# A change to a kernel

A Trainium2 kernel in Tile for eight cores. Each change is traced through the code before it is run; then its result is given, and at the end why.

## The inputs

From the reference program:

~~~python
D_MODEL = 1024
BATCH = 1
SEQ = 256
DEPTH = 1
D_RNN = 1024
RG_BLOCKS = 4
RG_BW = D_RNN // RG_BLOCKS
CONV_W = 4
RG_C = 8.0
N_HEADS = 16
N_KV = 4
HEAD_DIM = 64
HPG = N_HEADS // N_KV
CMP_LEN = 32
CMP_STRIDE = 16
CMP_HID = 256
SEL_LEN = 64
SEL_TOPN = 16
WINDOW = 512
Q_BLK = 64
D_FF = -(-8 * D_MODEL // (3 * 256)) * 256
EPS = 1e-6
FORCE_SCORE = 1e6
Q_W = N_HEADS * HEAD_DIM
KV_W = N_KV * HEAD_DIM
IN_SPLITS = (D_RNN, D_RNN, Q_W, KV_W, KV_W, KV_W, KV_W, KV_W, KV_W, 3 * N_HEADS, 2 * D_MODEL)
D_IN = sum(IN_SPLITS)
kernel_name = "hawk_nsa_parallel_gated_hybrid"
_drawn_inputs = setup_float32
def setup_float32(seed: int = 0) -> dict:
    key = jax.random.key(0)
    ks = jax.random.split(key, 32)
    f32 = jnp.float32
    L = DEPTH
    def nrm(k, shape, fan_in):
        return jax.random.normal(k, shape, f32) * (fan_in ** -0.5)
    a0 = jax.random.uniform(ks[8], (L, D_RNN), f32, 0.9, 0.999)
    return {
        "x": jax.random.normal(ks[0], (BATCH, SEQ, D_MODEL), f32),
        "norm1": 1.0 + 0.02 * jax.random.normal(ks[1], (L, D_MODEL), f32),
        "w_in": nrm(ks[2], (L, D_MODEL, D_IN), D_MODEL),
        "conv_w": nrm(ks[3], (L, CONV_W, D_RNN), CONV_W),
        "conv_b": 0.01 * jax.random.normal(ks[4], (L, D_RNN), f32),
        "rg_wa": nrm(ks[5], (L, RG_BLOCKS, RG_BW, RG_BW), RG_BW),
        "rg_ba": 0.01 * jax.random.normal(ks[6], (L, D_RNN), f32),
        "rg_wi": nrm(ks[7], (L, RG_BLOCKS, RG_BW, RG_BW), RG_BW),
        "rg_bi": 0.01 * jax.random.normal(ks[9], (L, D_RNN), f32),
        "rg_lambda": jnp.log(a0) - jnp.log1p(-a0),
        "q_norm": 1.0 + 0.02 * jax.random.normal(ks[10], (L, HEAD_DIM), f32),
        "k_norm": 1.0 + 0.02 * jax.random.normal(ks[11], (L, 3, HEAD_DIM), f32),
        "cmp_pos_k": 0.02 * jax.random.normal(ks[12], (L, CMP_LEN, HEAD_DIM), f32),
        "cmp_pos_v": 0.02 * jax.random.normal(ks[13], (L, CMP_LEN, HEAD_DIM), f32),
        "cmp_k_w1": nrm(ks[14], (L, CMP_LEN * HEAD_DIM, CMP_HID), CMP_LEN * HEAD_DIM),
        "cmp_k_w2": nrm(ks[15], (L, CMP_HID, HEAD_DIM), CMP_HID),
        "cmp_v_w1": nrm(ks[16], (L, CMP_LEN * HEAD_DIM, CMP_HID), CMP_LEN * HEAD_DIM),
        "cmp_v_w2": nrm(ks[17], (L, CMP_HID, HEAD_DIM), CMP_HID),
        "w_rg_out": nrm(ks[18], (L, D_RNN, D_MODEL), D_RNN),
        "w_nsa_out": nrm(ks[19], (L, Q_W, D_MODEL), Q_W),
        "w_o": nrm(ks[20], (L, D_MODEL, D_MODEL), D_MODEL),
        "norm2": 1.0 + 0.02 * jax.random.normal(ks[21], (L, D_MODEL), f32),
        "w_gate": nrm(ks[22], (L, D_MODEL, D_FF), D_MODEL),
        "w_up": nrm(ks[23], (L, D_MODEL, D_FF), D_MODEL),
        "w_down": nrm(ks[24], (L, D_FF, D_MODEL), D_FF),
    }
def setup_float32(seed=0):
    import zlib
    import numpy as np
    out = dict(_drawn_inputs(seed))
    spreads = {}
    factors = {'norm1': 6.776,
     'conv_b': 7.174,
     'rg_ba': 38.505,
     'rg_bi': 34.521,
     'q_norm': 8.0,
     'k_norm': 8.0,
     'cmp_pos_k': 41.208,
     'cmp_pos_v': 64.0,
     'norm2': 13.037}
    for name, (base, spread) in spreads.items():
        noise = np.random.default_rng([zlib.crc32(name.encode()), seed]).standard_normal(out[name].shape)
        drawn = base * np.exp(spread * noise) if base else spread * noise
        out[name] = __import__('jax').numpy.asarray(drawn.astype(out[name].dtype))
    for name, factor in factors.items():
        out[name] = (out[name] * factor).astype(out[name].dtype)
    return out
def setup_inputs():
    return {k: jnp.asarray(v).astype(jnp.bfloat16) for k, v in setup_float32(0).items()}
~~~

## The kernel

This version passes the check below. Parts that the changes do not touch are left out, as marked.

~~~python
import contextlib
import concourse.bass as bass
from concourse import mybir
from concourse.masks import make_identity
F32 = mybir.dt.float32
BF = mybir.dt.bfloat16
ALU = mybir.AluOpType
ACTF = mybir.ActivationFunctionType
AX = mybir.AxisListType
C8 = ("core_a", "core_b", "hbm")
C4 = ("core_a", "core_b")
GROUPS = [list(range(8))]
# ... lines 13 to 27 left out
def kernel(tc, ins, outs):
    nc = tc.nc
    V, S, G, T, SP = nc.vector, nc.scalar, nc.gpsimd, nc.tensor, nc.sync
    x, w_in, out = ins["x"], ins["w_in"][0], outs[0]
    with (
        tc.sbuf_pool(name="cst", bufs=1) as cst,
# ... lines 34 to 41 left out
    ):
# ... lines 43 to 48 left out
        prow1 = cst.tile([8, 128], BF, name="prow1")
        prowA = cst.tile([12, 128], BF, name="prowA")
        prowB = cst.tile([36, 128], BF, name="prowB")
        prow2 = cst.tile([8, 128], BF, name="prow2")
        lamc = cst.tile([128, 1], BF, name="lamc")
        SP.dma_start(out=xin[:, 0], in_=x[0, 0:128])
        S.dma_start(out=xin[:, 1], in_=x[0, 128:256])
        S.dma_start(out=prow1[:], in_=ins["norm1"][0].rearrange("(k p) -> k p", p=128))
        S.dma_start(out=lamc[:], in_=ins["rg_lambda"][0].rearrange("(p o) -> p o", o=1))
        sp_pid = SP.snap(SP.partition_id())
        sp_grp = SP.snap(sp_pid // 2)
        ident = cst.tile([128, 128], BF, name="ident")
        make_identity(nc, ident[:])
        one1 = cst.tile([128, 2], F32, name="one1")
        V.memset(one1[:], 1.0)
        V.memset(prowB[:], 0.0)
        ones = cst.tile([128, 128], BF, name="ones")
        V.memset(ones[:], 1.0)
        wz = cst.tile([128, 512], BF, name="wz")
        V.memset(wz[:], 0.0)
        def preload(func, after, name):
            d = cst.tile([128, 1], F32, name=name)
            S.activation(out=d[:], in_=after, func=func, scale=0.0, bias=1.0)
# ... lines 72 to 75 left out
        preload(ACTF.Softplus, one1[:, 0:1], "dm0")
        for dst, src in ((prowA[0:8, :], ins["conv_w"][0].rearrange("w (h p) -> (w h) p", p=128)),
# ... lines 78 to 82 left out
            G.dma_start(out=dst, in_=src)
        wi = w_in.rearrange("(k p) n -> p k n", p=128)
        w_q = wts.tile([128, 8, 128], BF, name="w_q")
        w_nat = wts.tile([128, 8, 304], BF, name="w_nat")
        w_rx = wts.tile([128, 8, 256], BF, name="w_rx")
        w_ry = wts.tile([128, 8, 128], BF, name="w_ry")
        w_kv = wts.tile([128, 8, 3, 64], BF, name="w_kv")
        w_mg = wts.tile([128, 8, 2, 128], BF, name="w_mg")
        KV0 = 3072
        w_c1 = wts.tile([128, 2, 16, 256], BF, name="w_c1")
        w_c2 = wts.tile([128, 2, 2, 64], BF, name="w_c2")
        w_a = wts.tile([128, 2, 2, 128], BF, name="w_a")
        w_ro = wts.tile([128, 1024], BF, name="w_ro")
        w_no = wts.tile([128, 1024], BF, name="w_no")
        SP.dma_start(out=w_q[:], in_=wi[:, :, bass.ds(sp_pid * 128 + 2048, 128)])
        SP.dma_start(out=w_rx[:], in_=wi[:, :, bass.ds(sp_grp * 256, 256)])
        SP.dma_start(out=w_a[:, 0], in_=ins["rg_wa"][0, 0].rearrange("(k p) n -> p k n", p=128))
        SP.dma_start(out=w_a[:, 1], in_=ins["rg_wi"][0, 0].rearrange("(k p) n -> p k n", p=128))
        for dst, src in ((0, 2), (1, 4), (2, 3), (3, 5)):
            SP.dma_start(out=w_nat[:, :, dst * 64:(dst + 1) * 64],
                         in_=wi[:, :, bass.ds(sp_grp * 64 + (KV0 + src * 256), 64)])
        SP.dma_start(out=w_nat[:, :, 256:304], in_=wi[:, :, 4608:4656])
        for m in range(2):
            SP.dma_start(out=w_kv[:, :, m, :], in_=wi[:, :, bass.ds(sp_grp * 64 + (KV0 + m * 256), 64)])
        SP.dma_start(out=w_c1[:, 0], in_=ins["cmp_k_w1"][0].rearrange("(j p) h -> p j h", p=128))
        SP.dma_start(out=w_c2[:, 0], in_=ins["cmp_k_w2"][0].rearrange("(j p) h -> p j h", p=128))
# ... lines 109 to 118 stand in the diff
        w_o = wts.tile([128, 8, 1024], BF, name="w_o")
        SP.dma_start(out=w_o[:, 0:4], in_=ins["w_o"][0, 0:512].rearrange("(k p) n -> p k n", p=128))
        SP.dma_start(out=w_o[:, 4:8], in_=ins["w_o"][0, 512:1024].rearrange("(k p) n -> p k n", p=128))
        w_g = wts.tile([128, 8, 352], BF, name="w_g")
        SP.dma_start(out=w_g[:], in_=ins["w_gate"][0].rearrange("(k p) n -> p k n", p=128))
        w_u = wts.tile([128, 8, 352], BF, name="w_u")
        SP.dma_start(out=w_u[:], in_=ins["w_up"][0].rearrange("(k p) n -> p k n", p=128))
        w_d = wts.tile([128, 3, 1024], BF, name="w_d")
        SP.dma_start(out=w_d[:, 0:2, :], in_=ins["w_down"][0, 0:256].rearrange("(k p) n -> p k n", p=128))
        SP.dma_start(out=w_d[0:96, 2, :], in_=ins["w_down"][0, 256:352])
        mhalf = cst.tile([128, 8], F32, name="mhalf")
        V.memset(mhalf[:], -0.5)
        qz = act.tile([128, 4, 256], BF, name="qz")
        V.memset(qz[:], 0.0)
        perm = cst.tile([128, 128], BF, name="perm")
        V.tensor_copy(perm[:, 0:64], ident[:, 64:128])
        V.tensor_copy(perm[:, 64:128], ident[:, 0:64])
        bones = cst.tile([128, 2], BF, name="bones")
        V.memset(bones[:], 0.0)
        V.memset(bones[0:64, 0:1], 1.0)
        V.memset(bones[64:128, 1:2], 1.0)
        mask = cst.tile([128, 128], BF, name="mask")
# ... lines 141 to 145 left out
        cb = ps([128, 512], name="cb", tag="c")
        warm(4)
        par1 = cst.tile([128, 8], F32, name="par1")
        ssx = act.tile([128, 2], F32, name="ssx")
        sq = tmp.tile([128, 1024], BF, name="sq")
        S.activation(out=sq[:], in_=xin[:, 0, :], func=ACTF.Square, accum_out=ssx[:, 0:1])
        pTs = [ps([128, 2, 256], BF, name="pT", tag=t) for t in "sssr"]
        def x_trans(i):
            for k in range(8):
                T.transpose(pTs[k // 2][:, k % 2, i * 128:(i + 1) * 128], xin[:, i, k * 128:(k + 1) * 128], ident[:])
        def pT(k):
            return pTs[k // 2][:, k % 2, :]
        x_trans(0)
        pps1 = ps([128, 8], BF, name="pps1")
        T.transpose(pps1[:], prow1[:], ident[0:8, 0:8])
        x_trans(1)
        sq = tmp.tile([128, 1024], BF, name="sq")
        V.tensor_tensor_reduce(out=sq[:], in0=xin[:, 1, :], in1=xin[:, 1, :], scale=1.0, scalar=0.0,
                               op0=ALU.mult, op1=ALU.add, accum_out=ssx[:, 1:2])
        V.tensor_copy(par1[:], pps1[:])
        V.tensor_scalar(out=ssx[:], in0=ssx[:], scalar1=1.0 / 1024, scalar2=1e-6, op0=ALU.mult, op1=ALU.add)
        rsx = act.tile([128, 2], F32, name="rsx")
        G.tensor_tensor(out=rsx[:], in0=ssx[:], in1=mhalf[:, 0:2], op=ALU.pow)
# ... lines 169 to 182 stand in the diff
        pq = ps([128, 256], name="pq")
        for a in range(4):
# ... lines 185 to 196 stand in the diff
        parB = cst.tile([128, 36], F32, name="parB")
        gk = cst.tile([128, 2], F32, name="gk")
        hb = cst.tile([128, 2], F32, name="hb")
# ... lines 200 to 212 stand in the diff
        def params_a():
            T.matmul(pA, lhsT=prowA[:], rhs=ident[0:12, 0:12], start=True, stop=True)
            V.tensor_copy(parA[:], pA)
            V.tensor_scalar(out=sp4[:, 0:1], in0=sp[:], scalar1=4.0, scalar2=None, op0=ALU.mult)
            V.tensor_scalar(out=sp4[:, 1:2], in0=sp[:], scalar1=-4.0, scalar2=None, op0=ALU.mult)
            V.tensor_scalar(out=hb[:], in0=parA[:, 10:12], scalar1=0.5, scalar2=None, op0=ALU.mult)
# ... lines 219 to 233 stand in the diff
            S.copy(Rb[:], pR)
        qsq = act.tile([128, 256], BF, name="qsq")
        def q_ev():
            V.tensor_copy(qz[0:64, 0, :], pq[0:64, :])
            V.tensor_copy(qz[64:128, 3, :], pq[64:128, :])
        rq = act.tile([128, 2, 2], F32, name="rq")
        rq0 = act.tile([128, 4], F32, name="rq0")
        def q_swap():
            pqs = ps([128, 256], name="pqs")
            T.matmul(pqs[:], lhsT=perm[:], rhs=qz[:, 0, :], start=True, stop=False)
            T.matmul(pqs[:], lhsT=perm[:], rhs=qz[:, 3, :], start=False, stop=True)
            V.tensor_copy(qz[64:128, 1, :], pqs[64:128, :])
            S.copy(qz[0:64, 2, :], pqs[0:64, :])
        def q_rms():
            prq = ps([128, 4], name="prq")
            for i in range(2):
                T.matmul(prq[:, 2 * i:2 * i + 2], lhsT=qsq[:, i * 128:(i + 1) * 128], rhs=bones[:], start=True, stop=True)
            for i in range(2):
                V.tensor_scalar(out=rq0[:, 2 * i:2 * i + 2], in0=prq[:, 2 * i:2 * i + 2], scalar1=1.0 / 64,
                                scalar2=eqk[:, i:i + 1], op0=ALU.mult, op1=ALU.add)
        kT = act.tile([128, 256], BF, name="kT")
        vN = act.tile([128, 2, 128], BF, name="vN")
        gth = act.tile([128, 2, 48], F32, name="gth")
        ssk = act.tile([128, 4], F32, name="ssk")
        rk = act.tile([128, 4], F32, name="rk")
        gt = act.tile([128, 2, 3, 2], F32, name="gt")
        pns = []
# ... lines 261 to 269 stand in the diff
            kk = tmp.tile([128, 128], F32, name="kk")
            V.tensor_copy(kk[:], p[:, 0:128])
            for a in range(2):
                sk = tmp.tile([128, 64], BF, name="sk")
                V.tensor_tensor_reduce(out=sk[:], in0=kk[:, a * 64:(a + 1) * 64], in1=kk[:, a * 64:(a + 1) * 64], scale=1.0, scalar=0.0,
                                       op0=ALU.mult, op1=ALU.add, accum_out=ssk[:, 2 * i + a:2 * i + a + 1])
            kks.append(kk)
            V.tensor_scalar(out=ssk[:, 2 * i:2 * i + 2], in0=ssk[:, 2 * i:2 * i + 2], scalar1=1.0 / 64,
                            scalar2=eqk[:, i:i + 1], op0=ALU.mult, op1=ALU.add)
            V.tensor_scalar(out=vN[:, i, :], in0=p[:, 128:256], scalar1=rsx[:, i:i + 1], scalar2=None, op0=ALU.mult)
        def nat_g(i):
            S.activation(out=gth[:, i, :], in_=pns[i][:, 256:304], func=ACTF.Tanh, scale=hrs[:, i:i + 1])
        kks = []
        kns = []
        def k_norm(i):
            kn = tmp.tile([128, 128], BF, name="kn")
            for a in range(2):
                V.tensor_scalar(out=kn[:, a * 64:(a + 1) * 64], in0=kks[i][:, a * 64:(a + 1) * 64],
                                scalar1=rk[:, 2 * i + a:2 * i + a + 1], scalar2=None, op0=ALU.mult)
            kns.append(kn)
        def k_trans():
            pk = ps([128, 256], BF, name="pk", tag="s")
            for i in range(2):
                T.transpose(pk[:, i * 128:(i + 1) * 128], kns[i][:], ident[:])
            V.tensor_scalar(out=kT[:], in0=pk[:], scalar1=gk[:, 0:1], scalar2=None, op0=ALU.mult)
        def gates():
            for i in range(2):
                V.tensor_scalar(out=gt[:, i], in0=gth[:, i, :].rearrange("p (b h) -> p b h", b=3)[:, :, bass.ds(v_pid * 2, 2)],
                                scalar1=0.5, scalar2=0.5, op0=ALU.mult, op1=ALU.add)
# ... lines 299 to 307 left out
        def scores():
            s0 = ps([128, 4, 128], name="s0", tag="s")
            sps.append(s0)
            for c in range(4):
                T.matmul(s0[:, c, :], lhsT=qz[:, c, 0:128], rhs=kT[:, 0:128], start=True, stop=False)
                T.matmul(s0[:, c, :], lhsT=ident[:], rhs=mask[:], start=False, stop=True)
            for h in range(2):
                s = ps([128, 2, 256], name="s1", tag="s")
                sps.append(s)
                for a in range(2):
                    T.matmul(s[:, a, :], lhsT=qz[:, 2 * h + a, 128:256], rhs=kT[:], start=True, stop=False)
                    T.matmul(s[:, a, 128:256], lhsT=ident[:], rhs=mask[:], start=False, stop=True)
        def smax(i, h):
            V.reduce_max(out=mx[:, i, 2 * h:2 * h + (4 if i == 0 else 2)], in_=sps[i + h][:], axis=AX.X)
            for g in ((0, 1) if i == 0 else (h,)):
                V.tensor_scalar(out=nb[:, i, 2 * g:2 * g + 2], in0=mx[:, i, 2 * g:2 * g + 2], scalar1=rq[:, i, g:g + 1],
                                scalar2=-1.0, op0=ALU.mult, op1=ALU.mult)
        def sexp(i, h):
            for a in range(2):
# ... lines 327 to 329 left out
                S.activation(out=dst, in_=src, func=ACTF.Exp, scale=rq[:, i, h:h + 1], bias=nb[:, i, c:c + 1],
                             accum_out=sums[:, i, c:c + 1])
        def pscale(i, h):
# ... lines 333 to 335 left out
            V.tensor_tensor(out=rs[:, i, c0:c1].rearrange("p (h a) -> p h a", a=2), in0=rs[:, i, c0:c1].rearrange("p (h a) -> p h a", a=2),
                            in1=gt[:, i, 1:3, hs_[0]:hs_[-1] + 1].rearrange("p a h -> p h a"), op=ALU.mult)
# ... lines 338 to 340 left out
        def ptrans(i, h):
            if i == 0:
                pt0 = ps([128, 4, 128], BF, name="pt0", tag="s")
                for c in range(4):
                    T.transpose(pt0[:, c, :], P0[:, c, :], ident[:])
                V.tensor_copy(PT0[:], pt0[:])
            else:
                pt1 = ps([128, 2, 2, 128], BF, name="pt1", tag="s")
                for a in range(2):
                    for b in range(2):
                        T.transpose(pt1[:, a, b, :], P1[:, 2 * h + a, b * 128:(b + 1) * 128], ident[:])
# ... lines 352 to 364 left out
        def rg_x(hf):
            p = projT(lambda k: w_rx[:, k, hf * 128:(hf + 1) * 128], "prx", tag="ar"[hf])
            rxs.append(p)
        def rg_zx(hf):
            p = rxs[hf]
            V.tensor_tensor(out=zx[:, hf, 3:259], in0=p[:], in1=Rb[:], op=ALU.mult)
        def rg_conv(hf):
            pc = ps([128, 256], name="pc", tag="ra"[hf])
            for j in range(4):
                T.matmul(pc[:], lhsT=cdiag[:, 2 * j + hf, :], rhs=zx[:, hf, j:j + 256], start=(j == 0), stop=(j == 3))
            V.tensor_scalar(out=xr[:, hf, :], in0=pc[:], scalar1=parA[:, 8 + hf:9 + hf], scalar2=None, op0=ALU.add)
        def rg_gate(m):
# ... lines 377 to 379 left out
            S.activation(out=thg[:, m, :], in_=p[:], func=ACTF.Tanh, scale=0.5, bias=hb[:, m:m + 1])
        def rg_a1():
            S.activation(out=av[:], in_=thg[:, 0, :], func=ACTF.Exp, scale=sp4[:, 1:2], bias=sp4[:, 1:2])
            S.activation(out=tl[:], in_=thg[:, 0, :], func=ACTF.Tanh, scale=sp4[:, 0:1], bias=sp4[:, 0:1])
        def rg_a2():
            V.tensor_tensor(out=a2[:], in0=av[:], in1=av[:], op=ALU.mult)
        def rg_a3():
            V.scalar_tensor_tensor(out=m2[:], in0=a2[:], scalar=1.0, in1=tl[:], op0=ALU.add, op1=ALU.mult)
        def rg_ui():
            V.scalar_tensor_tensor(out=u[:], in0=thg[:, 1, :], scalar=1.0,
                                   in1=xr[:, bass.ds(v_half, 1), :].rearrange("p o t -> p (o t)"), op0=ALU.add, op1=ALU.mult)
        def rg_sqrt():
            S.activation(out=m2[:], in_=m2[:], func=ACTF.Sqrt)
            preload(ACTF.Exp, m2[:, 1:2], "dm2")
        def rg_scan():
            V.memset(m2[:, 0:1], 1.0)
            V.tensor_tensor(out=u[:], in0=u[:], in1=m2[:], op=ALU.mult)
            V.tensor_tensor_scan(out=hs[:], data0=av[:], data1=u[:], initial=0.0, op0=ALU.mult, op1=ALU.add)
        SQC = 0.044715 ** 0.5
        GC = 0.7978845608028654
        def rg_y():
            p = projT(lambda k: w_ry[:, k, :], "pry", tag="r")
            V.tensor_tensor(out=zy[:], in0=p[:], in1=Rb[:], op=ALU.mult)
            S.activation(out=y2[:], in_=zy[:], func=ACTF.Square, scale=SQC)
            V.scalar_tensor_tensor(out=y2[:], in0=y2[:], scalar=1.0, in1=zy[:], op0=ALU.add, op1=ALU.mult)
        def rg_y2():
            S.activation(out=y2[:], in_=y2[:], func=ACTF.Tanh, scale=GC)
            V.scalar_tensor_tensor(out=zy[:], in0=y2[:], scalar=1.0, in1=zy[:], op0=ALU.add, op1=ALU.mult)
        def rg_u():
            V.scalar_tensor_tensor(out=ua[:], in0=zy[:], scalar=0.25, in1=hs[:], op0=ALU.mult, op1=ALU.mult)
        def out_proj(w, act_in, dst, tags):
            for n2 in range(4):
                p = ps([128, 2, 256], name="po", tag=tags[n2])
                for n in range(2):
                    T.matmul(p[:, n, :], lhsT=w[:, (2 * n2 + n) * 128:(2 * n2 + n + 1) * 128], rhs=act_in, start=True, stop=True)
                if n2 % 2 == 0:
                    V.tensor_copy(dst[:, 2 * n2:2 * n2 + 2, :], p[:])
                else:
                    S.copy(dst[:, 2 * n2:2 * n2 + 2, :], p[:])
        ya = act.tile([128, 8, 256], BF, name="ya")
# ... lines 420 to 433 stand in the diff
        st4 = act.tile([128, 4], F32, name="st4")
        st5 = act.tile([128, 4], F32, name="st5")
        def strided(ap, hf):
            a0 = ap[:, hf:hf + 1]
            return bass.AP(a0.tensor, a0.offset, [list(a0.ap[0]), [2, 16], [16, 15]])
        cps = []
        def cmp_z(m):
            p = projT(lambda k: w_kv[:, k, m:m + 2].rearrange("p a b -> p (a b)"), "pkc")
            cps.append(p)
        def cmp_blk(m):
# ... lines 444 to 462 stand in the diff
        def cmp_w2(m):
            for c in range(2):
                T.matmul(pc2[0:15, m, :], lhsT=hidb[:, m, c, :], rhs=w_c2[:, m, c, :], start=(c == 0), stop=(c == 1))
# ... lines 466 to 497 stand in the diff
                T.matmul(pct[:, c, :], lhsT=pcn[:, c, :], rhs=ident[:], start=True, stop=True)
            V.tensor_copy(pcT[0:16], pct[:])
        oT = act.tile([128, 256], BF, name="oT")
        ovs = []
        def pv_main():
            po = ps([128, 2, 128], name="pov")
            ovs.append(po)
            for h in range(2):
                r = slice(64 * h, 64 * h + 64)
                for a in range(2):
                    T.matmul(po[r, 0, :], lhsT=vN[:, 0, a * 64:(a + 1) * 64], rhs=PT0[:, 2 * h + a, :], start=(a == 0), stop=False)
                T.matmul(po[r, 0, :], lhsT=vc[:], rhs=pcT[:, h, :], start=False, stop=True)
                for a in range(2):
                    for b in range(2):
                        T.matmul(po[r, 1, :], lhsT=vN[:, b, a * 64:(a + 1) * 64], rhs=PT1[:, 2 * h + a, b, :],
                                 start=(a == 0 and b == 0), stop=False)
                T.matmul(po[r, 1, :], lhsT=vc[:], rhs=pcT[:, 2 + h, :], start=False, stop=True)
            V.tensor_copy(oT[:], po[:].rearrange("p a b -> p (a b)"))
        mgz = act.tile([128, 2, 256], F32, name="mgz")
        mgt = act.tile([128, 2, 256], BF, name="mgt")
        mg_r = act.tile([128, 8, 2, 32], BF, name="mg_r")
        def mg(m):
            p = projT(lambda k: w_mg[:, k, m, :], "pmg")
            V.tensor_tensor(out=mgz[:, m, :], in0=p[:], in1=Rb[:], op=ALU.mult)
            S.activation(out=mgt[:, m, :], in_=mgz[:, m, :], func=ACTF.Tanh, scale=0.5)
        h2r = act.tile([128, 8, 8, 32], BF, name="h2r")
        Rn = act.tile([128, 8, 32], F32, name="Rn")
        x1c = act.tile([128, 8, 32], BF, name="x1c")
        yd_r = [act.tile([128, 8, 128], BF, name=f"yd_r{i}") for i in range(2)]
        fr = [act.tile([128, 8, 128], BF, name=f"fr{i}") for i in range(2)]
        dsts = [ya_r, mg_r, yb_r, h2r, Rn, x1c, *yd_r, *fr]
        cc = stack.enter_context(tc.collective(replica_groups=GROUPS, shared_outs=[d[:] for d in dsts], sems=len(dsts)))
        def xchg(dst, src, **pat):
# ... lines 531 to 617 stand in the diff
        rg_u()
        pscale(0, 0)
        ptrans(0, 0)
        pscale(1, 0)
# ... lines 622 to 640 stand in the diff
        order.enter_context(tc.manual_schedule(engines={mybir.EngineType.PE}))
        def sum8(src, tag):
            p = ps([128, 256], name="psum8", tag=tag)
# ... lines 644 to 650 stand in the diff
        p = sum8(ya_r, "a")
        V.scalar_tensor_tensor(out=t1[:], in0=mg_r[:, :, 0, :], scalar=1.0, in1=p[:].rearrange("p (a b) -> p a b", a=8),
                               op0=ALU.add, op1=ALU.mult)
        px1 = ps([128, 8, 32], name="px1", tag="s")
        warm(5)
        p = sum8(yb_r, "a")
        V.scalar_tensor_tensor(out=t2[:], in0=mg_r[:, :, 1, :], scalar=1.0, in1=p[:].rearrange("p (a b) -> p a b", a=8),
                               op0=ALU.add, op1=ALU.mult)
        V.tensor_tensor(out=tT[:], in0=t1[:], in1=t2[:], op=ALU.add)
        warm(3)
        for n in range(8):
            T.matmul(px1[:, n, :], lhsT=xown[:, n * 128:(n + 1) * 128], rhs=ident2[:], start=True, stop=False)
            for k in range(8):
                T.matmul(px1[:, n, :], lhsT=w_o[:, k, n * 128:(n + 1) * 128], rhs=tT[:, k, :], start=False, stop=(k == 7))
        warm(4)
        h2 = act.tile([128, 8, 32], BF, name="h2")
        V.tensor_tensor(out=h2[:], in0=px1[:], in1=g2h[:].unsqueeze(2).to_broadcast([128, 8, 32]), op=ALU.mult)
        xchg(h2r, h2[:], repeat="R p k t -> S p k R t")
        x1q = act.tile([128, 8, 32], BF, name="x1q")
        S.activation(out=x1q[:], in_=px1[:], func=ACTF.Square, scale=0.5)
# ... lines 671 to 675 left out
        V.tensor_scalar(out=r2[:, 0, :], in0=pn2[:], scalar1=1.0 / 1024, scalar2=1e-6, op0=ALU.mult, op1=ALU.add)
        S.activation(out=r2[:, 0, :], in_=r2[:, 0, :], func=ACTF.Sqrt)
        preload(ACTF.Silu, r2[:, 0, 0:1], "dm4")
        V.reciprocal(r2[:, 1, :], r2[:, 0, :])
        xchg(Rn, r2[:, 1, :], repeat="R p t -> S p R t")
        x1b = act.tile([128, 8, 32], BF, name="x1b")
        V.tensor_scalar(out=x1b[:], in0=px1[:], scalar1=0.5, scalar2=None, op0=ALU.mult)
        xchg(x1c, x1b[:], rearrange="R p S t -> S p R t")
        ff = act.tile([128, 3, 256], BF, name="ff")
        Rf = Rn[:].rearrange("p a b -> p (a b)")
        for f in range(3):
# ... lines 687 to 696 left out
            S.activation(out=sg[0:m, :], in_=sg[0:m, :], func=ACTF.Silu)
# ... lines 698 to 701 left out
        pdn = [[ps([128, 512], name="pdn", tag=t) for t in tt] for tt in ("ss", "sc")]
# ... lines 703 to 709 left out
        for i in range(2):
# ... lines 711 to 713 left out
            S.copy(yd[i][:, 512:1024], pdn[i][1][:])
            xchg(yd_r[i], yd[i][:].rearrange("p (s c) -> p s c", s=8), rearrange="R p S c -> S p R c")
        warm(3)
        for i in range(2):
            pf = ps([128, 128], name="pf", tag="a")
            T.matmul(pf[:], lhsT=x1c[:].rearrange("p a b -> p (a b)")[:, i * 128:(i + 1) * 128], rhs=ident[:],
                     start=True, stop=False)
            for r in range(8):
                T.matmul(pf[:], lhsT=ident[:], rhs=yd_r[i][:, r, :], start=False, stop=(r == 7))
            V.tensor_copy(fo[i][:], pf[:])
            xchg(fr[i], fo[i][:], repeat="R p c -> S p R c")
            (SP if i == 0 else S).dma_start(out=out[0, i * 128:(i + 1) * 128, :], in_=fr[i][:].rearrange("p a b -> p (a b)"))
        order.close()
~~~

## The check

Each version is built for the chip and then run in the instruction-level simulator with its race detector on. The run must end, and the outputs must be finite and agree with the reference within bounds. A version can fail by a data race, a semaphore race, a deadlock, NaN or inf, wrong values, a read of memory that it has not written, or a refusal by the build. The simulator fills memory that was never written with NaN and refuses most reads of bytes that still belong to an earlier tile. Tile gives a tile its slot at its first write; tiles of one tag take their slots in the order in which the code first writes them, while other ready work may be reordered; a deadlock over slots is found when the kernel is built.

## Change 1, to the kernel above

~~~diff
--- before.py
+++ after.py
@@ -109,10 +109,10 @@
         SP.dma_start(out=w_ry[:], in_=wi[:, :, bass.ds(sp_pid * 128 + 1024, 128)])
         SP.dma_start(out=w_c1[:, 1], in_=ins["cmp_v_w1"][0].rearrange("(j p) h -> p j h", p=128))
         SP.dma_start(out=w_c2[:, 1], in_=ins["cmp_v_w2"][0].rearrange("(j p) h -> p j h", p=128))
+        SP.dma_start(out=w_mg[:, :, 0, :], in_=wi[:, :, bass.ds(sp_pid * 128 + 4656, 128)])
         SP.dma_start(out=w_ro[:], in_=ins["w_rg_out"][0])
+        SP.dma_start(out=w_mg[:, :, 1, :], in_=wi[:, :, bass.ds(sp_pid * 128 + 5680, 128)])
         SP.dma_start(out=w_no[:], in_=ins["w_nsa_out"][0])
-        for m in range(2):
-            SP.dma_start(out=w_mg[:, :, m, :], in_=wi[:, :, bass.ds(sp_pid * 128 + (4656 + 1024 * m), 128)])
         xown = act.tile([128, 1024], BF, name="xown")
         V.memset(xown[:], 0.0)
         SP.dma_start(out=xown[0:32, :], in_=x[0, bass.ds(sp_pid * 32, 32), :])
@@ -169,14 +169,10 @@
         eqk = act.tile([128, 2], F32, name="eqk")
         V.tensor_scalar(out=eqk[:], in0=ssx[:], scalar1=1e-6, scalar2=None, op0=ALU.mult)
         hT = act.tile([128, 8, 256], BF, name="hT")
-        hL = act.tile([128, 8, 256], BF, name="hL")
-        def projT(w, name, lo=False, tag="a"):
+        def projT(w, name, tag="a"):
             p = ps([128, 256], name=name, tag=tag)
             for k in range(8):
-                T.matmul(p[:], lhsT=w(k), rhs=hT[:, k, :], start=(k == 0), stop=(k == 7 and not lo))
-            if lo:
-                for k in range(8):
-                    T.matmul(p[:], lhsT=w(k), rhs=hL[:, k, :], start=False, stop=(k == 7))
+                T.matmul(p[:], lhsT=w(k), rhs=hT[:, k, :], start=(k == 0), stop=(k == 7))
             return p
         sp = cst.tile([128, 1], F32, name="sp")
         S.activation(out=sp[:], in_=lamc[:], func=ACTF.Softplus, scale=-1.0)
@@ -185,12 +181,9 @@
             S.activation(out=hT[:, a, :], in_=pT(a), func=ACTF.Copy, scale=par1[:, a:a + 1])
             V.tensor_scalar(out=hT[:, a + 4, :], in0=pT(a + 4), scalar1=par1[:, a + 4:a + 5], scalar2=None, op0=ALU.mult)
             for k in (a, a + 4):
-                T.matmul(pq[:], lhsT=w_q[:, k, :], rhs=hT[:, k, :], start=(k == 0), stop=False)
-        preload(ACTF.Exp, sp[:], "dm1")
+                T.matmul(pq[:], lhsT=w_q[:, k, :], rhs=hT[:, k, :], start=(k == 0), stop=(k == 7))
         sp4 = cst.tile([128, 2], F32, name="sp4")
         hrs = act.tile([128, 2], F32, name="hrs")
-        rsh = act.tile([128, 2], BF, name="rsh")
-        rsl = act.tile([128, 2], F32, name="rsl")
         dg = act.tile([128, 2, 2, 128], BF, name="dg")
         Rb = act.tile([128, 256], F32, name="Rb")
         parA = cst.tile([128, 12], F32, name="parA")
@@ -200,13 +193,15 @@
         cdiag = cst.tile([128, 8, 128], BF, name="cdiag")
         ident2 = cst.tile([128, 32], BF, name="ident2")
         g2h = cst.tile([128, 8], F32, name="g2h")
-        cm01 = cst.tile([128, 2, 2, 15], F32, name="cm01")
-        cmb = cst.tile([128, 2, 2, 15], F32, name="cmb")
+        cmask = cst.tile([128, 2, 15], BF, name="cmask")
+        cval = cst.tile([128, 2], F32, name="cval")
+        gtv = act.tile([128, 2, 2], F32, name="gtv")
+        posb = cst.tile([128, 32], BF, name="posb")
         kcT = act.tile([128, 15], BF, name="kcT")
         vc = act.tile([128, 64], BF, name="vc")
         pcT = act.tile([128, 4, 128], BF, name="pcT")
         pcn = act.tile([128, 4, 16], BF, name="pcn")
-        blk = act.tile([128, 2, 16, 16], BF, name="blk")
+        blk = act.tile([128, 2, 16, 15], BF, name="blk")
         G.affine_select(out=mask[:], in_=mask[:], compare_op=ALU.is_ge, fill=-1e30, base=0,
                         pattern=[[-1, 128]], channel_multiplier=1)
         pA, pB, pR = cb[:, 208:220], cb[:, 220:256], cb[:, 256:512]
@@ -219,15 +214,15 @@
         def params_b():
             T.matmul(pB, lhsT=prowB[:], rhs=ident[0:36, 0:36], start=True, stop=True)
             V.tensor_copy(parB[:], pB)
+            G.tensor_copy(posb[:], parB[:, 4:36])
             V.tensor_scalar(out=gk[:, 0:1], in0=parB[:, 0:1], scalar1=parB[:, 1:2], scalar2=0.125, op0=ALU.mult, op1=ALU.mult)
             V.tensor_scalar(out=gk[:, 1:2], in0=parB[:, 0:1], scalar1=parB[:, 2:3], scalar2=0.125, op0=ALU.mult, op1=ALU.mult)
         def diag_r():
             for i in range(2):
-                G.tensor_scalar(out=dg[:, 0, i, :], in0=ident[:], scalar1=rsx[:, i:i + 1], scalar2=None, op0=ALU.mult)
-            G.tensor_copy(rsh[:], rsx[:])
-            G.tensor_tensor(out=rsl[:], in0=rsx[:], in1=rsh[:], op=ALU.subtract)
+                V.tensor_scalar(out=dg[:, 0, i, :], in0=ident[:], scalar1=rsx[:, i:i + 1], scalar2=None, op0=ALU.mult)
             for i in range(2):
-                G.tensor_scalar(out=dg[:, 1, i, :], in0=ident[:], scalar1=rsl[:, i:i + 1], scalar2=None, op0=ALU.mult)
+                V.scalar_tensor_tensor(out=dg[:, 1, i, :], in0=ident[:], scalar=rsx[:, i:i + 1], in1=dg[:, 0, i, :],
+                                       op0=ALU.mult, op1=ALU.subtract)
         def bcast_r():
             for l in range(2):
                 T.matmul(pR, lhsT=ones[:], rhs=dg[:, l].rearrange("p a b -> p (a b)"), start=(l == 0), stop=(l == 1))
@@ -261,9 +256,7 @@
         def nat(i):
             p = ps([128, 304], name="pnat", tag="s")
             for k in range(8):
-                T.matmul(p[:], lhsT=hT[:, k, i * 128:(i + 1) * 128], rhs=w_nat[:, k, :], start=(k == 0), stop=False)
-            for k in range(8):
-                T.matmul(p[:, 0:128], lhsT=hL[:, k, i * 128:(i + 1) * 128], rhs=w_nat[:, k, 0:128], start=False, stop=(k == 7))
+                T.matmul(p[:], lhsT=hT[:, k, i * 128:(i + 1) * 128], rhs=w_nat[:, k, :], start=(k == 0), stop=(k == 7))
             pns.append(p)
         def nat_ev(i):
             p = pns[i]
@@ -420,14 +413,14 @@
         ya_r = act.tile([128, 8, 8, 32], BF, name="ya_r")
         yb = act.tile([128, 8, 256], BF, name="yb")
         yb_r = act.tile([128, 8, 8, 32], BF, name="yb_r")
-        hidps = cb[:, 0:64].rearrange("p (m c n) -> p m c n", m=2, c=2)
+        hidps = cb[:, 0:60].rearrange("p (m c n) -> p m c n", m=2, c=2)
         pc2 = cb[:, 64:192].rearrange("p (m d) -> p m d", m=2)
         pkt = cb[0:64, 192:207]
         sc = cb[:, 256:316].rearrange("p (a b c) -> p a b c", a=2, b=2)
-        hidx = act.tile([128, 2, 2, 15], F32, name="hidx")
         hid2 = act.tile([128, 2, 2, 15], F32, name="hid2")
         hidb = act.tile([128, 2, 2, 15], BF, name="hidb")
         kcs = act.tile([128, 64], BF, name="kcs")
+        kch = act.tile([128, 64], F32, name="kch")
         kcn = act.tile([128, 64], BF, name="kcn")
         ssc = act.tile([128, 2], F32, name="ssc")
         e4 = act.tile([128, 4, 15], F32, name="e4")
@@ -444,19 +437,18 @@
             for hf in range(2):
                 p = cps[(m + hf) % 2]
                 r = slice(64 * hf, 64 * hf + 64)
-                V.tensor_tensor(out=blk[r, m, :, 0:15], in0=strided(p[r, :], hf), in1=strided(Rb[r, :], hf), op=ALU.mult)
+                V.tensor_tensor(out=blk[r, m], in0=strided(p[r, :], hf), in1=strided(Rb[r, :], hf), op=ALU.mult)
         def cmp_hid(m):
             for c in range(2):
                 for j in range(16):
+                    T.matmul(hidps[:, m, c, :], lhsT=w_c1[:, m, j, c * 128:(c + 1) * 128],
+                             rhs=posb[:, 16 * m + j:16 * m + j + 1].to_broadcast([128, 15]), start=(j == 0), stop=False)
+                for j in range(16):
                     T.matmul(hidps[:, m, c, :], lhsT=w_c1[:, m, j, c * 128:(c + 1) * 128], rhs=blk[:, m, j, :],
-                             start=(j == 0), stop=(j == 15))
+                             start=False, stop=(j == 15))
         def cmp_gelu(m):
-            hx, h2_ = hidx[:, m], hid2[:, m]
-            V.tensor_copy(hx, hidps[:, m, :, 15:16].to_broadcast([128, 2, 15]))
-            V.tensor_tensor(out=hx, in0=hidps[:, m, :, 0:15], in1=hx, op=ALU.add)
+            hx, h2_ = hidps[:, m], hid2[:, m]
             S.activation(out=h2_, in_=hx, func=ACTF.Square, scale=SQC)
-        def cmp_gelu2(m):
-            hx, h2_ = hidx[:, m], hid2[:, m]
             V.scalar_tensor_tensor(out=h2_, in0=h2_, scalar=1.0, in1=hx, op0=ALU.add, op1=ALU.mult)
             S.activation(out=h2_, in_=h2_, func=ACTF.Tanh, scale=GC)
             V.scalar_tensor_tensor(out=hidb[:, m], in0=h2_, scalar=1.0, in1=hx, op0=ALU.add, op1=ALU.mult)
@@ -466,32 +458,32 @@
             if m == 1:
                 V.tensor_scalar(out=vc[0:15, :], in0=pc2[0:15, 1, :], scalar1=0.5, scalar2=None, op0=ALU.mult)
         def cmp_kn():
-            S.activation(out=kcs[0:15, :], in_=pc2[0:15, 0, :], func=ACTF.Square, scale=0.5, accum_out=ssc[0:15, 0:1])
+            V.tensor_scalar(out=kch[0:15, :], in0=pc2[0:15, 0, :], scalar1=0.5, scalar2=None, op0=ALU.mult)
+            V.tensor_tensor_reduce(out=kcs[0:15, :], in0=kch[0:15, :], in1=kch[0:15, :], scale=1.0, scalar=0.0,
+                                   op0=ALU.mult, op1=ALU.add, accum_out=ssc[0:15, 0:1])
             V.tensor_scalar(out=ssc[0:15, 0:1], in0=ssc[0:15, 0:1], scalar1=1.0 / 64, scalar2=1e-6, op0=ALU.mult, op1=ALU.add)
             G.tensor_tensor(out=ssc[0:15, 1:2], in0=ssc[0:15, 0:1], in1=mhalf[0:15, 0:1], op=ALU.pow)
-            V.tensor_scalar(out=kcn[0:15, :], in0=pc2[0:15, 0, :], scalar1=ssc[0:15, 1:2], scalar2=0.5, op0=ALU.mult, op1=ALU.mult)
+            V.tensor_scalar(out=kcn[0:15, :], in0=kch[0:15, :], scalar1=ssc[0:15, 1:2], scalar2=None, op0=ALU.mult)
         def cmp_s():
             T.matmul(pkt, lhsT=kcn[0:15, :], rhs=ident[0:15, 0:15], start=True, stop=True)
             V.tensor_scalar(out=kcT[0:64, :], in0=pkt, scalar1=gk[0:64, 1:2], scalar2=None, op0=ALU.mult)
             for i in range(2):
                 for h in range(2):
-                    T.matmul(sc[:, i, h, :], lhsT=qz[:, 2 * h, i * 128:(i + 1) * 128], rhs=kcT[:], start=True, stop=True)
-        def b15(ap):
-            return ap.unsqueeze(2).to_broadcast([128, 4, 15])
+                    T.matmul(sc[:, i, h, :], lhsT=qz[:, 2 * h, i * 128:(i + 1) * 128], rhs=kcT[:], start=True, stop=False)
+                    T.matmul(sc[:, i, h, :], lhsT=ident[:], rhs=cmask[:, i, :], start=False, stop=True)
         def cmp_sm():
-            V.tensor_tensor(out=e4[:], in0=sc.rearrange("p a b c -> p (a b) c"), in1=b15(rq[:].rearrange("p a b -> p (a b)")), op=ALU.mult)
-            V.tensor_tensor(out=e4[:], in0=e4[:], in1=cmb[:].rearrange("p a b c -> p (a b) c"), op=ALU.add)
-            V.reduce_max(out=st4[:], in_=e4[:], axis=AX.X)
-            V.tensor_tensor(out=e4[:], in0=e4[:], in1=b15(st4[:]), op=ALU.subtract)
-            S.activation(out=e4[:], in_=e4[:], func=ACTF.Exp)
+            V.reduce_max(out=st4[:], in_=sc.rearrange("p a b c -> p (a b) c"), axis=AX.X)
+            V.scalar_tensor_tensor(out=st4[:], in0=st4[:], scalar=-1.0, in1=rq[:].rearrange("p a b -> p (a b)"),
+                                   op0=ALU.mult, op1=ALU.mult)
+            for i in range(2):
+                for h in range(2):
+                    S.activation(out=e4[:, 2 * i + h, :], in_=sc[:, i, h, :], func=ACTF.Exp, scale=rq[:, i, h:h + 1],
+                                 bias=st4[:, 2 * i + h:2 * i + h + 1], accum_out=st5[:, 2 * i + h:2 * i + h + 1])
         def cmp_sm2():
-            V.tensor_tensor(out=e4[:], in0=e4[:], in1=cm01[:].rearrange("p a b c -> p (a b) c"), op=ALU.mult)
-            V.reduce_sum(out=st5[:], in_=e4[:], axis=AX.X)
-            V.tensor_scalar(out=st5[:], in0=st5[:], scalar1=1e-30, scalar2=None, op0=ALU.max)
+            V.tensor_tensor(out=gtv[:], in0=gt[:, :, 0, :], in1=cval[:].unsqueeze(2).to_broadcast([128, 2, 2]), op=ALU.mult)
             V.reciprocal(st5[:], st5[:])
-            V.tensor_tensor(out=st5[:].rearrange("p (i h) -> p i h", i=2), in0=st5[:].rearrange("p (i h) -> p i h", i=2),
-                            in1=gt[:, :, 0, :], op=ALU.mult)
-            V.tensor_tensor(out=pcn[:, :, 0:15], in0=e4[:], in1=b15(st5[:]), op=ALU.mult)
+            V.tensor_tensor(out=st5[:], in0=st5[:], in1=gtv[:].rearrange("p i h -> p (i h)"), op=ALU.mult)
+            V.tensor_tensor(out=pcn[:, :, 0:15], in0=e4[:], in1=st5[:].unsqueeze(2).to_broadcast([128, 4, 15]), op=ALU.mult)
         def cmp_pt():
             pct = ps([16, 4, 128], name="pct")
             for c in range(4):
@@ -531,87 +523,88 @@
             sem = cc.sems[[d is dst for d in dsts].index(True)]
             inc = cc.remote_dma_broadcast_einops(dst[:], src, remote_sem=sem, **pat)
             cc.wait_inc(sem, inc, acquire=[dst[:]])
+        S.activation(out=qsq[:], in_=pq[:], func=ACTF.Square)
+        diag_r()
+        params_a()
+        bcast_r()
         rg_x(0)
-        params_a()
+        q_ev()
+        for r in (0, 2, 4, 6):
+            S.activation(out=cdiag[:, r, :], in_=ident[:], func=ACTF.Copy, scale=parA[:, r:r + 1])
         rg_x(1)
-        diag_r()
-        bcast_r()
-        for r in (0, 2, 4, 6, 1, 3, 5, 7):
-            S.activation(out=cdiag[:, r, :], in_=ident[:], func=ACTF.Copy, scale=parA[:, r:r + 1])
+        rg_zx(0)
+        for r in (1, 3, 5, 7):
+            V.tensor_scalar(out=cdiag[:, r, :], in0=ident[:], scalar1=parA[:, r:r + 1], scalar2=None, op0=ALU.mult)
+        rg_zx(1)
         for dst, src in ((prowB[4:20, :], ins["cmp_pos_k"][0].rearrange("(j l) d -> j (l d)", l=2)),
                          (prowB[20:36, :], ins["cmp_pos_v"][0].rearrange("(j l) d -> j (l d)", l=2)),
                          (prow2[:], ins["norm2"][0].rearrange("(k p) -> k p", p=128))):
             G.dma_start(out=dst, in_=src)
-        for k in range(8):
-            if k == 7:
-                rg_zx(0)
-                rg_zx(1)
-                rg_conv(0)
-                rg_conv(1)
-            V.scalar_tensor_tensor(out=hL[:, k, :], in0=pT(k), scalar=par1[:, k:k + 1], in1=hT[:, k, :],
-                                   op0=ALU.mult, op1=ALU.subtract)
-            T.matmul(pq[:], lhsT=w_q[:, k, :], rhs=hL[:, k, :], start=False, stop=(k == 7))
-        S.activation(out=qsq[:], in_=pq[:], func=ACTF.Square)
+        G.memset(kcT[:], 0.0)
+        G.memset(vc[:], 0.0)
+        G.memset(pcT[:], 0.0)
+        G.memset(pcn[:], 0.0)
+        G.memset(cmask[:], 0.0)
+        G.memset(cval[:], 1.0)
+        for i in range(2):
+            G.affine_select(out=cmask[:, i, :], in_=cmask[:, i, :], compare_op=ALU.is_ge, fill=-1e30,
+                            base=128 * i - 31, pattern=[[-16, 15]], channel_multiplier=1)
+            G.affine_select(out=cmask[:, i, :], in_=cmask[:, i, :], compare_op=ALU.is_ge, fill=0.0,
+                            base=128 * i - 31, pattern=[[0, 15]], channel_multiplier=1)
+            G.affine_select(out=cval[:, i:i + 1], in_=cval[:, i:i + 1], compare_op=ALU.is_ge, fill=0.0,
+                            base=128 * i - 31, pattern=[[0, 1]], channel_multiplier=1)
+        G.tensor_scalar(out=ident2[:], in0=ident[:, 0:32], scalar1=2.0, scalar2=None, op0=ALU.mult)
+        preload(ACTF.Exp, sp[:], "dm1")
+        q_swap()
+        q_rms()
+        rg_conv(0)
+        rg_conv(1)
         rg_gate(0)
         rg_gate(1)
         rg_a1()
-        q_ev()
-        nat(0)
         V.tensor_scalar(out=hrs[:], in0=rsx[:], scalar1=0.5, scalar2=None, op0=ALU.mult)
         rg_ui()
-        q_swap()
-        q_rms()
         rg_a2()
+        nat(0)
+        nat(1)
         nat_ev(0)
         rg_a3()
-        nat(1)
         G.tensor_copy(w_kv[:, :, 2, :], w_kv[:, :, 0, :])
         G.tensor_tensor(out=rk[:, 0:2], in0=ssk[:, 0:2], in1=mhalf[:, 0:2], op=ALU.pow)
         rg_sqrt()
         nat_ev(1)
         G.tensor_tensor(out=rk[:, 2:4], in0=ssk[:, 2:4], in1=mhalf[:, 0:2], op=ALU.pow)
         G.tensor_tensor(out=rq[:].rearrange("p a b -> p (a b)"), in0=rq0[:], in1=mhalf[:, 0:4], op=ALU.pow)
+        params_b()
         nat_g(0)
         nat_g(1)
-        params_b()
         cmp_z(0)
         k_norm(0)
+        cmp_z(1)
         k_norm(1)
-        cmp_z(1)
-        for m in range(2):
-            G.tensor_copy(blk[:, m, :, 15], parB[:, 4 + 16 * m:20 + 16 * m])
         k_trans()
         cmp_blk(0)
         scores()
-        G.memset(kcT[:], 0.0)
-        G.memset(vc[:], 0.0)
-        G.memset(pcT[:], 0.0)
-        G.memset(pcn[:], 0.0)
-        G.memset(cm01[:], 1.0)
-        for i in range(2):
-            for h in range(2):
-                G.affine_select(out=cm01[:, i, h, :], in_=cm01[:, i, h, :], compare_op=ALU.is_ge, fill=0.0,
-                                base=128 * i - 31, pattern=[[-16, 15]], channel_multiplier=1)
-        G.tensor_scalar(out=cmb[:], in0=cm01[:], scalar1=-1.0, scalar2=1e30, op0=ALU.add, op1=ALU.mult)
-        G.tensor_scalar(out=ident2[:], in0=ident[:, 0:32], scalar1=2.0, scalar2=None, op0=ALU.mult)
         smax(0, 0)
         order.close()
+        cmp_hid(0)
+        cmp_gelu(0)
+        cmp_w2(0)
+        cmp_kn()
+        cmp_s()
         sexp(0, 0)
-        cmp_hid(0)
         smax(1, 0)
         sexp(0, 1)
-        cmp_gelu(0)
-        cmp_gelu2(0)
         smax(1, 1)
         rg_scan()
+        gates()
         sexp(1, 0)
-        cmp_w2(0)
-        cmp_kn()
+        cmp_sm()
         cmp_blk(1)
         sexp(1, 1)
-        gates()
-        cmp_s()
-        cmp_sm()
+        cmp_hid(1)
+        cmp_gelu(1)
+        cmp_w2(1)
         cmp_sm2()
         rg_y()
         rg_y2()
@@ -622,19 +615,15 @@
         ptrans(1, 0)
         pscale(1, 1)
         ptrans(1, 1)
-        cmp_hid(1)
-        cmp_gelu(1)
-        cmp_gelu2(1)
-        cmp_w2(1)
         cmp_pt()
+        pv_main()
         out_proj(w_ro, ua[:], ya, "rara")
         xchg(ya_r, ya[:].rearrange("p n (s t) -> p n s t", s=8), rearrange="R p n S t -> S p R n t")
-        pv_main()
         out_proj(w_no, oT[:], yb, "rsrs")
         mg(0)
         mg(1)
+        xchg(yb_r, yb[:].rearrange("p n (s t) -> p n s t", s=8), rearrange="R p n S t -> S p R n t")
         xchg(mg_r, mgt[:].rearrange("p m (s t) -> p m s t", s=8), rearrange="R p m S t -> S p R m t")
-        xchg(yb_r, yb[:].rearrange("p n (s t) -> p n s t", s=8), rearrange="R p n S t -> S p R n t")
         ppg = ps([128, 8], BF, name="ppg")
         T.transpose(ppg[:], prow2[:], ident[0:8, 0:8])
         V.tensor_scalar(out=g2h[:], in0=ppg[:], scalar1=0.5, scalar2=None, op0=ALU.mult)
@@ -644,7 +633,7 @@
             for r in range(8):
                 T.matmul(p[:], lhsT=ident[:], rhs=src[:, r].rearrange("p a b -> p (a b)"), start=(r == 0), stop=(r == 7))
             return p
-        preload(ACTF.Sqrt, yb[:, 7, 255:256], "dm3")
+        preload(ACTF.Sqrt, mgt[:, 1, 255:256], "dm3")
         t1 = act.tile([128, 8, 32], F32, name="t1")
         t2 = act.tile([128, 8, 32], F32, name="t2")
         tT = act.tile([128, 8, 32], BF, name="tT")
~~~

### Trace

1. The hunks in order.
 - `w_mg` loads are split in two and issued between `w_ro` and `w_no`.
 - `hL` and the `lo` arm of `projT` go.
 - `pq` stops at k == 7, and preload "dm1" moves.
 - `rsh`, `rsl`, `cm01`, `cmb` and `hidx` go; `cmask`, `cval`, `gtv`, `posb` and `kch` come; `blk` narrows to 15 columns.
 - `params_b` writes `posb`; `diag_r` moves to VectorE.
 - `nat` loses its low half.
 - `hidps` becomes `cb[:, 0:60]`, and the position bias is accumulated in PSUM.
 - `cmp_gelu` merges with `cmp_gelu2`.
 - The compressed-branch norm and softmax are rewritten.
 - The call order changes, with tags a, r, s and the bank `cb`.
 - `pv_main` moves ahead of the first `out_proj`; the `yb_r` and `mg_r` exchanges swap; "dm3" reads `mgt`.

2. `w_mg`: the old starts were 4656 + 1024*m, so 4656 and 5680. The new lines give those two, each into [128, 8, 128]. Both halves are written before `mg(m)` reads them. Same bytes.

3. `pq` accumulation. The loop emits k as 0,4, 1,5, 2,6, 3,7. `start=(k == 0)` is on the first matmul and `stop=(k == 7)` on the last. `qsq` and `q_ev` read `pq` after that. `nat` has k = 0..7 over all 304 columns with one start. No caller shown passes `lo=`, and every printed use of `hL` has been removed.

4. `diag_r`: `dg[:, 0, i]` is bf16(ident*rsx), and `dg[:, 1, i]` is ident*rsx minus that, the rounding residue. `bcast_r` sums both through `ones` into `pR`. The old code took the same residue through `rsh`. The operands are SBUF at partition 0 and the scalar is a [128,1] fp32 pointer, so they are legal on VectorE.

5. `posb` is written by `G.tensor_copy(posb[:], parB[:, 4:36])`, SBUF to SBUF, after `V.tensor_copy(parB[:], pB)`. `prowB` rows 4..35 come from DMAs issued before `params_b()` in code order. Index check: m=0 reads columns 0..15 (prowB rows 4..19, k); m=1 reads 16..31 (rows 20..35, v). The removed copy used `4 + 16 * m`. The inputs are bf16, so the cast is exact.

6. Does the new accumulation in `cmp_hid` survive the shared bank? For m=0, c=0: pos j=0 has start, pos j=1..15 add, blk j=0..14 add, blk j=15 stops. Then c=1 starts. The Trainium skill's PSUM page says a first matmul clears the written bits of the whole bank, not the data, so c=0's finished columns keep their values. An open group would be damaged by a start elsewhere in `cb`: `pc2`, `pkt`, `sc` and `pA/pB/pR` all live there.

7. That is the serious question, because `order.close()` now precedes `cmp_hid(0)` and both modules' groups. Could `cmp_s` be placed inside `cmp_hid(1)`? All these views belong to the single tile `cb`, dependencies are tracked per bank within a tensor, and two PE accesses to one bank keep queue order in trace order. In the trace `cmp_s()` stands wholly before `cmp_hid(1)`, and each group is contiguous. The pair in `cmp_s`, `start=True, stop=False` then ident times `cmask` with `start=False`, is adjacent too. Cross-engine readers of `sc` and `hidps` are serialised with the PE writes by the same tracking, so no bank collision opens.

8. `cmp_gelu` reads `hidps[:, m]`, shape [128, 2, 15], from ScalarE, then VectorE twice with one PSUM input each (`in1=hx`), `h2_` being SBUF. One PSUM tensor per VectorE instruction respects the PSUM page. `cmp_gelu2` has no remaining caller.

9. `blk[r, m]` is [64, 16, 15]; `strided` is 16 by 15 with largest offset 1 + 30 + 224 = 255, inside 256. Both halves (hf 0 and 1) are written, so all 128 partitions of `blk[:, m, j, :]` are filled. Rows are 30 bytes; bf16 operands need only 2-byte starts.

10. The masks. `cmask` is 0 where p + 128i - 31 - 16c >= 0, else -1e30. The second select refills with 0 the rows where p + 128i - 31 < 0: p = 0..30 of i=0, and none of i=1 (base 97). `cval` is 0 on exactly those rows. For p=0, i=0: sc stays plain, the exponent is finite, st5 is at least 1, and `gtv` = 0 makes `pcn` 0. For p=31: column 0 is valid and the others get -1e30*rq, so exp gives 0. Identity times -1e30 off the diagonal is zero, not NaN. The removed 1e-30 floor is not needed, since the maximum contributes 1.

11. `cmp_sm`: st4 = -max*rq, index 2i+h on both sides; each activation writes a [128,15] slice and one accumulator column. `cmp_sm2` reads `gt`, written by `gates()`, now called before `cmp_sm`. Columns 0:15 of `pcn` are written, and column 15 holds the earlier `G.memset`. `kcT`, `vc` and `pcT` are memset earlier too, ahead of their partial writes.

12. `cmp_kn`: `kch` is 0.5*pc2 in fp32, rows 0:15, written before both reads. The sum of squares and the `kcn` scaling match the old 0.5 factors.

13. PSUM slots. The old order kept `pTs[3]` live across `rg_x(1)`, so tag r has at least two slots; `pq` with `prx` 0 means a has at least two (assuming untagged `ps` is tag a; its definition is left out). New order: `pq`, `prx0` (a), `prx1` (r). `q_ev`, the square, `rg_zx(0)` and `rg_zx(1)` precede `q_swap`, so `pqs`, `prq` and the first conv tile find released slots. `pTs` are free after the `hT` loop. On s, `pns` 0 and 1 end at `nat_g`, `pk` ends at `kT`, and then `scores` takes three. On a, `cps` 0 and 1 end at `cmp_blk(1)`, with no a tile printed in between. `rg_gate`'s allocation is left out. Every release precedes its taker in trace order, so no cycle shows.

14. `pv_main` moved: PT0, PT1, vc, `pcT` and vN are all written earlier. The exchanges pick semaphores by destination, `dst is d`, so swapping two calls keeps the semaphores distinct. "dm3" reads `mgt` after `mg(1)`; scale 0 and bias 1 give a finite value.

15. Precision is what remains. Dropping `hL` leaves h at bf16 for q and k. The factors 8.0 on `q_norm` and `k_norm` make the logits' spread about 64, so a relative rounding near 0.0015 shifts a logit by about 0.1. But `qz`, `kn` and `kT` are already bf16 and cause shifts of the same size. The other projections used `hT` alone, and the reference's inputs are bf16. With 4 selection blocks and a top-16, no selection can flip. The error grows by a modest factor; the bounds are not printed.

16. Weighing: nothing is certain to fail. The riskiest new access is the longer `hidps` accumulation in the shared bank, closed by the contiguous `start=(j == 0), stop=False` through `stop=(j == 15)` in trace order on `cb`. The residual risk is wrong values from the lost low half. The forecast is a pass.

Verdict before the run: it passes the check (chance of passing: 75 in 100).

### Result

The version passed the check.

## Why change 1 passed

A near version produced NaN or inf:

~~~text
concourse.bass_interp.WorkerFailure: Worker process crashed during simulation: 1 (exit code 1), 2 (exit code 1), 3 (exit code 1), 4 (exit code 1), 5 (exit code 1), 6 (exit code 1), 7 (exit code 1), 8 (exit code 1)
Worker 1 raised bass_rust.NonfiniteError: dt.float32@cb_215_set+256:[[512, 128], [1, 15]]_acted has 270 nonfinite elements, 14.0625%
(The other workers' errors are in this exception's `raised`, and on stderr.)
~~~

From that version to this one:

~~~diff
--- before.py
+++ after.py
@@ -550,4 +550,6 @@
             G.affine_select(out=cmask[:, i, :], in_=cmask[:, i, :], compare_op=ALU.is_ge, fill=-1e30,
                             base=128 * i - 31, pattern=[[-16, 15]], channel_multiplier=1)
+            G.affine_select(out=cmask[:, i, :], in_=cmask[:, i, :], compare_op=ALU.is_ge, fill=0.0,
+                            base=128 * i - 31, pattern=[[0, 15]], channel_multiplier=1)
             G.affine_select(out=cval[:, i:i + 1], in_=cval[:, i:i + 1], compare_op=ALU.is_ge, fill=0.0,
                             base=128 * i - 31, pattern=[[0, 1]], channel_multiplier=1)
~~~

The likeliest break was the new compressed softmax on rows that see no block: p = 0..30 of i = 0, where p - 31 - 16c is negative for all 15 columns. The score matmul adds `cmask` before the exponential. Left at -1e30, such a row has a maximum of about -1e30. The exponential then takes `scale=rq[:, i, h:h + 1]` and bias -max*rq, two terms near 1e30*rq that must cancel. The Trainium skill's ScalarE page gives the affine step one rounding, while the bias was rounded beforehand. The likely remainder is therefore bias rounding error, enormous at that size, and exp overflows where it is positive.

The near version lacks only the second select, with `fill=0.0` and `pattern=[[0, 15]]`. Its message names an activated [128, 15] view at `cb` offset 256, which is `sc[:, 0, 0, :]`. The 270 bad elements of 1920 make 18 full rows, fitting among the 31.

Here that select resets the 31 rows to 0, so the scores stay ordinary and `cval` zeroes the gate through `gtv`. The earlier code added its mask after scaling, subtracted the maximum directly, and multiplied by `cm01`. Deciding rule: the code's arithmetic plus that page.

On a chip. No chip run of this version is shown, and a pass in the simulator leaves that open.

The trace in hindsight. Step 10 decided it: it followed the second select to rows 0..30 of i = 0 and the zero in `cval`. Step 16 nevertheless ranked the `hidps` accumulation as the riskiest access; the near version shows that the mask was a place where the change could break. Step 7 is false in "`order.close()` now precedes `cmp_hid(0)`": the earlier code also closed it before `cmp_hid(0)`, with only `sexp(0, 0)` between, so nothing is new there. The "now" of step 11 is wrong in the same way, since `gates()` already stood before `cmp_sm()`. Step 1 is false about the `w_mg` loads: the old loop already issued two, and of the new ones only the second stands between `w_ro` and `w_no`, while the first stands before `w_ro`. Step 13 assumed the default tag and the slot counts of left-out lines; the completed build settles that doubt. Step 15 left open whether the larger error stays within the unprinted bounds; the pass settles that the lost low half stays within them.

To carry over. When a softmax mask moves ahead of a scale-and-bias exponential, check each row whose entries are all masked: its maximum must stay ordinary, and its output must be zeroed elsewhere.
